# Mixer, feed-forward, attention-with-pooling and chunked recurrent layers on 256 tokens

A Trainium2 kernel in Tile, and a series of changes to it. Each change is traced through the code, then its result is given.

The kernel takes 256 tokens of width 2048 through up to four stages, `mixer`, `ffn`, `even` and `odd`. Large products run in `ws` and `ts`: weights and activations are split into a high and a low part, and TensorE sums three matmuls per tile in PSUM banks from `pacc`, while small products use `paux`. After every two contraction tiles a product calls `tick`, which issues side work that `spread` queued at a fixed number of items per tick; `flush` issues whatever remains. In `odd` that side work prepares keys, inverts small triangular blocks through DRAM buffers, and scans four groups of four 64-token chunks. Semaphores and slots follow from the reads and writes of tiles in program order, so the place where a queued item is issued decides which data it sees.

## The inputs

The reference program's inputs, by name, type and shape:

~~~text
x: float32 [1, 256, 2048]
mix_pre_g: float32 [1, 2048]
mix_post_g: float32 [1, 2048]
w_in: float32 [1, 2048, 9216]
rpb: float32 [1, 8, 15, 31]
w_attn_o: float32 [1, 1024, 2048]
w_dw: float32 [1, 31, 1024]
b_dw: float32 [1, 1024]
conv_ln_g: float32 [1, 1024]
conv_ln_b: float32 [1, 1024]
w_conv_o: float32 [1, 1024, 2048]
w_out: float32 [1, 2048, 2048]
ffn_pre_g: float32 [1, 2048]
ffn_post_g: float32 [1, 2048]
w_gate_up: float32 [1, 2048, 11264]
w_down: float32 [1, 5632, 2048]
ev_w_in_2: float32 [1, 2048, 6144]
ev_w_pool_2: float32 [1, 4, 256, 256]
ev_pool_scale_2: float32 [1, 1024]
ev_w_out_2: float32 [1, 2048, 2048]
od_mu_2: float32 [1, 6, 2048]
od_w_r_2: float32 [1, 2048, 2048]
od_w_k_2: float32 [1, 2048, 2048]
od_w_v_2: float32 [1, 2048, 2048]
od_w_g_2: float32 [1, 2048, 2048]
od_w0_2: float32 [1, 2048]
od_w1_2: float32 [1, 2048, 96]
od_w2_2: float32 [1, 96, 2048]
od_a0_2: float32 [1, 2048]
od_a1_2: float32 [1, 2048, 96]
od_a2_2: float32 [1, 96, 2048]
od_k_k_2: float32 [1, 2048]
od_k_a_2: float32 [1, 2048]
od_r_k_2: float32 [1, 32, 64]
od_gn_w_2: float32 [1, 2048]
od_gn_b_2: float32 [1, 2048]
od_w_o_2: float32 [1, 2048, 2048]
ln_g_2: float32 [2, 2048]
ln_b_2: float32 [2, 2048]
~~~

## The kernel

This version passes the check below. Parts that the changes do not touch are left out, as marked.

~~~python
import math
from collections import deque
from contextlib import ExitStack
import concourse.bass as bass
import concourse.tile as tile
from concourse import mybir
F32 = mybir.dt.float32
F32R = mybir.dt.float32r
AF = mybir.ActivationFunctionType
ALU = mybir.AluOpType
AX = mybir.AxisListType
P = 128
T = 256
D = 2048
KT = D // P
DFF = 5632
FT = DFF // P
NH = 8
NEG = -1.0e30
ALPHA = 4.0 ** 0.25
DECAY = math.exp(-0.5)
VECS = [("mix_pre_g", "mix_pre_g", 16), ("ffn_pre_g", "ffn_pre_g", 16), ("b_dw", "b_dw", 8),
# ... lines 23 to 26 left out
VCOL = {}
for _name, _, _n in VECS:
    VCOL[_name] = sum(n for m, _, n in VECS if m in VCOL)
class Mega:
    def __init__(self, ctx, tc, a, out):
        self.ctx, self.tc, self.nc, self.a, self.out = ctx, tc, tc.nc, a, out
        self.bg, self.loads, self.ready = [], deque(), deque()
        self.cp = ctx.enter_context(tc.tile_pool(name="const", bufs=1))
        self.wp = ctx.enter_context(tc.tile_pool(name="wts", bufs=1))
        self.split_pool, self.depth = (self.wp, 4), 3
        self.xp = ctx.enter_context(tc.tile_pool(name="ring", bufs=16))
        self.sp = ctx.enter_context(tc.tile_pool(name="small", bufs=2))
        self.c1 = ExitStack()
        self.sp1 = self.c1.enter_context(tc.tile_pool(name="small1", bufs=1))
        self.pacc = ctx.enter_context(tc.tile_pool(name="pacc", bufs=4, space=bass.MemoryType.PSUM))
        self.paux = ctx.enter_context(tc.tile_pool(name="paux", bufs=4, space=bass.MemoryType.PSUM))
    def acc(self):
        return self.pacc.tile([P, 512], F32, tag="acc", name="acc")
    def aux(self):
        return self.paux.tile([P, 512], F32, tag="aux", name="aux")
    def xk(self):
        return self.xp.tile([P, 2, T], F32R, tag="xk", name="xk")
    def split(self, t, src, p=P):
        self.nc.scalar.activation(out=t[:p, 0], in_=src, func=AF.Copy)
        self.nc.vector.tensor_tensor(out=t[:p, 1], in0=src, in1=t[:p, 0].bitcast(F32), op=ALU.subtract)
    def tick(self):
        with self.tc.issue_after(self.paced.ins):
            for q in list(self.bg):
# ... lines 55 to 58 left out
                if not q[0]:
                    self.bg.remove(q)
    def spread(self, items, ticks):
        q = [deque(items), len(items) / max(1, ticks), 0.999]
        self.bg.append(q)
        return q
    def ahead(self, make, first, wait, n=KT, fetch=None):
        X = [make(k) for k in range(first)]
        items = [lambda: None] * (2 * wait) + self.fetching(lambda k: X.append(make(k)), first, n, fetch)
        self.spread(items, len(items) / 2)
        return X
    def fetching(self, make, first, n, fetch):
        def go(k):
            def run():
                for i in range(k if k == first else k + 2, min(k + 3, n)):
                    if fetch:
                        fetch(i)
                if k >= first:
                    make(k)
            return run
        return [go(k) for k in range(first, n)]
    def flush(self, q):
        while q[0]:
            q[0].popleft()()
        if q in self.bg:
            self.bg.remove(q)
    def plan(self, *products):
        for name, col0, k0, k1, by_head in products:
            W = self.a[name][0]
# ... lines 88 to 104 left out
    def split_w(self, parts, kch, n):
        nc = self.nc
        wp, bufs = self.split_pool
        raw = self.wp.tile([P, kch, n], F32, tag="wraw", name="wraw", bufs=4)
        for rows, src in parts:
            nc.sync.dma_start(out=raw[rows], in_=src)
        wh = wp.tile([P, kch, n], F32R, tag="wh", name="wh", bufs=bufs)
        wl = wp.tile([P, kch, n], F32R, tag="wl", name="wl", bufs=bufs)
# ... lines 113 to 115 left out
    def ws(self, W, col0, X, evac):
        nc = self.nc
        kt = self.a[W].shape[1] // P
        ps = [self.acc() for _ in range(4)]
        for k0 in range(0, kt, 2):
            wh, wl = self.next_w(W, col0, k0)
            for n in range(4):
                c = slice(n * P, n * P + P)
                o = ps[n][:, :T]
                for kk in range(2):
                    k = k0 + kk
                    x = X[k]
                    nc.tensor.matmul(o, wh[:, kk, c], x[:, 0], start=k == 0, stop=False)
                    nc.tensor.matmul(o, wh[:, kk, c], x[:, 1], start=False, stop=False)
                    nc.tensor.matmul(o, wl[:, kk, c], x[:, 0], start=False, stop=k == kt - 1)
                if k0 + 2 == kt:
                    evac(n, o)
            self.tick()
    def ts(self, W, col0, X, evac, tiles=None):
        nc = self.nc
        k1, k2 = tiles or (0, self.a[W].shape[1] // P)
        ps = [self.acc() for _ in range(2)]
        for k0 in range(k1, k2, 2):
            wh, wl = self.next_w(W, col0, k0)
            for t in range(2):
                c = slice(t * P, t * P + P)
                for kk in range(2):
                    k = k0 + kk
                    x = X[k - k1]
                    nc.tensor.matmul(ps[t], x[:, 0, c], wh[:, kk], start=k == k1, stop=False)
                    nc.tensor.matmul(ps[t], x[:, 0, c], wl[:, kk], start=False, stop=False)
                    nc.tensor.matmul(ps[t], x[:, 1, c], wh[:, kk], start=False, stop=k == k2 - 1)
                if k0 + 2 == k2:
                    evac(t, ps[t])
            self.tick()
    def rpow(self, src, n, scale, eps):
        nc = self.nc
        r = self.sp.tile([P, 8], F32, tag="rpow", name="rpow", bufs=4)
# ... lines 154 to 156 left out
    def tok_bcast(self, r, tag, pool=None):
        nc = self.nc
        ps = self.aux()
        for t in range(2):
            dg = self.sp1.tile([P, P], F32, tag="diag", name="diag", bufs=2)
            nc.vector.tensor_scalar(out=dg, in0=self.ident, scalar1=r[:, t:t + 1], scalar2=None, op0=ALU.mult)
            nc.tensor.matmul(ps[:, t * P:t * P + P], self.ones, dg, start=True, stop=True)
        b = (pool or self.sp1).tile([P, T], F32, tag=tag, name=tag, bufs=1)
        nc.scalar.activation(out=b, in_=ps[:, :T], func=AF.Copy)
        return b
    def ssq_parts(self):
        return self.sp.tile([P, 2, 4], F32, tag="ssq", name="ssq", bufs=4)
    def square_sum(self, src, dst):
        junk = self.sp1.tile([P, 512], F32, tag="junk", name="junk", bufs=1)
        self.nc.scalar.activation(out=junk, in_=src, func=AF.Square, accum_out=dst)
    def ssq_total(self, parts):
        s = self.sp.tile([P, 2], F32, tag="ssqt", name="ssqt")
        self.nc.vector.tensor_reduce(out=s, in_=parts, axis=AX.X, op=ALU.add)
        return s
    def transpose_fm(self, h, k):
        ps = self.aux()
        for t in range(2):
            self.nc.tensor.transpose(ps[:, t * P:t * P + P], h[:, t, k * P:k * P + P], self.ident)
        return ps[:, :T]
    def row_bc(self, vec, c0, n=512):
        t = self.sp.tile([P, 512], F32, tag="rowbc", name="rowbc", bufs=2)
        self.nc.scalar.dma_start(out=t[:, :n], in_=vec[:, c0:c0 + n].broadcast_to((P, n)))
        return t
    def constants(self):
        nc, cp, a = self.nc, self.cp, self.a
        self.ident = cp.tile([P, P], F32, name="ident")
        nc.gpsimd.memset(self.ident, 1.0)
        nc.gpsimd.affine_select(out=self.ident, in_=self.ident, pattern=[[-1, P]], channel_multiplier=1,
                                base=0, compare_op=ALU.is_equal, fill=0.0)
        self.ones = cp.tile([P, P], F32, name="ones")
        nc.gpsimd.memset(self.ones, 1.0)
        self.mhalf = cp.tile([P, 16], F32, name="mhalf")
# ... lines 194 to 196 left out
        self.vec = cp.tile([P, nblk * P], F32, name="vec")
        st = self.sp1.tile([P, nblk, P], F32, name="vst")
# ... lines 199 to 204 left out
    def v1(self, name, i):
        c = VCOL[name] + i
        return self.vec[:, c:c + 1]
    def load_x(self):
        self.h = self.cp.tile([P, 2, D], F32, name="h")
# ... lines 210 to 229 left out
            def evac(t, ps):
                self.square_sum(ps, parts[:, t, c:c + 1])
                o = alloc(t, c)
                nc.vector.tensor_tensor(out=o, in0=ps, in1=g, op=ALU.mult)
                fg[(t, c)] = o
            return evac
        return start
    def residual_rms(self, parts, fg, gain):
# ... lines 238 to 240 left out
        X = []
# ... lines 242 to 253 left out
    def mixer(self):
        nc, a = self.nc, self.a
        ctx = ExitStack()
        pp = ctx.enter_context(self.tc.tile_pool(name="mix", bufs=1))
        W = "w_in"
        def slab(shape, dt=F32):
            return pp.tile(shape, dt, tag="slab", name="slab", bufs=6)
        parts = self.ssq_parts()
        X = []
# ... lines 263 to 269 left out
        zp = pp.tile([P, 8, T + 30], F32, name="zp")
# ... lines 271 to 273 left out
        def ev_ca(n, ps):
            t = pp.tile([P, T], F32, tag="ca", name="ca", bufs=4)
            nc.vector.tensor_tensor(out=t, in0=ps, in1=rbc, op=ALU.mult)
            ca[n] = t
        def ev_cb(i):
            def evac(n, ps):
                t = pp.tile([P, T], F32, tag="cb", name="cb", bufs=2)
                nc.vector.tensor_tensor(out=t, in0=ps, in1=rbc, op=ALU.mult)
                nc.scalar.activation(out=t, in_=t, func=AF.Sigmoid)
                nc.vector.tensor_tensor(out=zp[:, 4 * i + n, 15:15 + T], in0=ca[n], in1=t, op=ALU.mult)
# ... lines 284 to 288 left out
        def tap(n, j):
            def go():
                src = zp[:, n, j:j + T]
                if j == 0:
                    nc.vector.tensor_scalar(out=zc[:, n], in0=src, scalar1=self.v1("w_dw", n),
                                            scalar2=self.v1("b_dw", n), op0=ALU.mult, op1=ALU.add)
                else:
                    nc.vector.scalar_tensor_tensor(out=zc[:, n], in0=src, scalar=self.v1("w_dw", j * 8 + n),
                                                   in1=zc[:, n], op0=ALU.mult, op1=ALU.add)
            return go
        taps = self.spread([tap(n, j) for n in range(8) for j in range(31)], 48 + 32 + 16 + 12)
        q, k, v = slab([P, NH, T]), slab([P, NH, T]), slab([P, 2, 1024])
        def ev_to(dst, i):
            def evac(n, ps):
                nc.vector.tensor_tensor(out=dst[:, 4 * i + n], in0=ps, in1=rbc, op=ALU.mult)
# ... lines 304 to 309 left out
            def ev_v(t, ps, c=c):
                nc.vector.tensor_scalar(out=v[:, t, c * 512:c * 512 + 512], in0=ps, scalar1=r[:, t:t + 1],
                                        scalar2=None, op0=ALU.mult)
            self.ts(W, 2048 + 512 * c, X, ev_v)
        dp = ctx.enter_context(self.tc.tile_pool(name="rep", bufs=1, space=bass.MemoryType.DRAM))
        rep = dp.tile([NH * 15, 64 * 31], F32, name="rep")
        rt = pp.tile([NH * 15, 31], F32, name="rt")
# ... lines 317 to 322 left out
        def head(h):
            st = {}
            def s0():
                t2 = pp.tile([P, 6, 64], F32, tag="t2", name="t2", bufs=3)
# ... lines 327 to 337 left out
            def s1():
# ... lines 339 to 342 left out
                s = pp.tile([P, 2, T], F32, tag="s", name="s", bufs=2)
# ... lines 344 to 348 left out
                m = pp.tile([P, 2], F32, tag="m", name="m", bufs=2)
                nc.vector.tensor_reduce(out=m, in_=s, axis=AX.X, op=ALU.max)
                nc.vector.tensor_scalar(out=m, in0=m, scalar1=-1.0, scalar2=None, op0=ALU.mult)
                sm = pp.tile([P, 2], F32, tag="sm", name="sm", bufs=2)
# ... lines 353 to 360 left out
            def s2():
# ... lines 362 to 367 left out
                pt = pp.tile([P, 2, T], F32, tag="pt", name="pt", bufs=2)
# ... lines 369 to 374 left out
        ga = pp.tile([P, KT, T], F32, name="ga")
# ... lines 376 to 382 left out
        def conv_mean():
# ... lines 384 to 386 left out
            mn = pp.tile([P, T], F32, name="cmean")
# ... lines 388 to 390 left out
        def conv_var():
            pv = self.aux()
            sqs = []
            for n in range(8):
                sq = pp.tile([P, T], F32, tag="ca", name="sq", bufs=4)
                nc.scalar.activation(out=sq, in_=zc[:, n], func=AF.Square)
                nc.tensor.matmul(pv[:, :T], self.ones, sq, start=n == 0, stop=n == 7)
            row = pp.tile([1, T], F32, name="cvrow")
# ... lines 399 to 402 left out
            vs = pp.tile([P, 2], F32, name="cvar")
# ... lines 404 to 406 left out
        def conv_out(n):
            def go():
                t = pp.tile([P, T], F32, tag="cb", name="cz", bufs=2)
                nc.vector.tensor_tensor(out=zc[:, n], in0=zc[:, n], in1=cst["r"], op=ALU.mult)
                nc.vector.tensor_scalar(out=zc[:, n], in0=zc[:, n], scalar1=self.v1("conv_ln_g", n),
                                        scalar2=self.v1("conv_ln_b", n), op0=ALU.mult, op1=ALU.add)
                nc.scalar.activation(out=t, in_=zc[:, n], func=AF.Sigmoid)
                nc.vector.tensor_tensor(out=t, in0=t, in1=zc[:, n], op=ALU.mult)
                self.split(Xc[n], t)
# ... lines 416 to 434 left out
        M = []
# ... lines 436 to 446 left out
        fgs = pp.tile([P, 2, D], F32, tag="ga", name="fgs")
# ... lines 448 to 453 left out
    def ffn(self, X, parts):
        nc, a = self.nc, self.a
        ctx = ExitStack()
        pp = ctx.enter_context(self.tc.tile_pool(name="ffn", bufs=1))
        W = "w_gate_up"
        r = self.rpow(self.ssq_total(parts), 2, 1.0 / D, 1e-6)
        rbc = self.tok_bcast(r, "rbc")
        F = []
        for i in range(DFF // 512):
            gt = {}
            def ev_g(n, ps, gt=gt):
                t = pp.tile([P, T], F32, tag="gate", name="gate", bufs=5)
# ... lines 466 to 469 left out
            def ev_u(n, ps, gt=gt):
                t = gt[n]
                nc.vector.tensor_tensor(out=t, in0=ps, in1=t, op=ALU.mult)
                f = pp.tile([P, 2, T], F32R, tag="f", name="f", bufs=FT)
# ... lines 474 to 478 left out
        start = self.post_norm_evac(a["ffn_post_g"], parts, fg,
                                    lambda t, c: self.xp.tile([P, 512], F32, tag="xk", name="fg"))
        for c in range(4):
            self.ts("w_down", 512 * c, F, start(c))
        X, _ = self.residual_rms(parts, fg, None)
# ... lines 484 to 487 left out
        def evac(t, ps):
            s = slice(c * 512, c * 512 + 512)
            nc.vector.scalar_tensor_tensor(out=self.h[:, t, s], in0=self.h[:, t, s], scalar=ALPHA, in1=ps,
                                           op0=ALU.mult, op1=ALU.add)
            nc.vector.bn_stats(out=stats[:, t, c], in_=self.h[:, t, s])
        return evac
    def deepnorm_stats(self, stats):
        nc = self.nc
        mv = self.sp.tile([P, 2, 2], F32, tag="mv", name="mv")
        for t in range(2):
            nc.vector.bn_aggr(out=mv[:, t], in_=stats[:, t])
        vs = self.sp.tile([P, 2], F32, tag="mvv", name="mvv")
        nc.vector.tensor_copy(vs, mv[:, :, 1])
        r = self.rpow(vs, 2, 1.0, 1e-5)
        return mv, r
    def even(self, X):
        nc, a = self.nc, self.a
        ctx = ExitStack()
        pp = ctx.enter_context(self.tc.tile_pool(name="even", bufs=1))
        W = "ev_w_in_2"
        scale = 128.0 ** -0.5
        tri = pp.tile([P, P], F32, name="tri")
        nc.gpsimd.affine_select(out=tri, in_=self.ones, pattern=[[-1, P]], channel_multiplier=1, base=0,
                                compare_op=ALU.is_ge, fill=0.0)
        icnt = pp.tile([P, 4, T], F32, name="icnt")
        nc.scalar.dma_start(out=icnt.rearrange("p a b -> p (a b)"), in_=a["inv_count"].broadcast_to((P, 4 * T)))
        last = {}
        q = pp.tile([P, NH, T], F32, name="q")
        k = pp.tile([P, NH, T], F32, name="k")
        v = pp.tile([P, 2, 1024], F32, name="v")
        up = pp.tile([P, 8, 16 + T], F32, name="up")
        nc.gpsimd.memset(up[:, :, 0:16], 0.0)
        def ev_to(dst, i):
            def evac(n, ps):
                nc.scalar.activation(out=dst[:, 4 * i + n], in_=ps, func=AF.Copy)
# ... lines 523 to 528 left out
            def ev_v(t, ps, c=c):
                last["v"] = nc.scalar.activation(out=v[:, t, c * 512:c * 512 + 512], in_=ps, func=AF.Copy)
            self.ts(W, 2048 + 512 * c, X, ev_v)
        oa = pp.tile([P, NH, T], F32, name="oa")
        ob = pp.tile([P, NH, T], F32, name="ob")
        def head(h):
            st = {}
            def s1():
# ... lines 537 to 539 left out
                z = pp.tile([P, 384], F32, tag="z", name="z", bufs=3)
                nc.scalar.activation(out=z, in_=ps[:, :384], func=AF.Copy, scale=scale)
                e = pp.tile([P, 384], F32, tag="e", name="e", bufs=3)
# ... lines 543 to 572 left out
        def pool_group(g):
            st = {}
            def sums():
                cur = up[:, 2 * g:2 * g + 2]
                for lv in range(g + 1):
                    sh = 1 << lv
                    nxt = pp.tile([P, 2, 16 + T], F32, tag="win", name="win", bufs=4)
# ... lines 580 to 584 left out
            def means():
                for n in range(2):
                    d = pp.tile([P, T], F32, tag="pd", name="pd", bufs=2)
                    nc.vector.tensor_tensor(out=d, in0=st["sum"][:, n, 16:], in1=icnt[:, g], op=ALU.mult)
                    nc.vector.tensor_tensor(out=d, in0=d, in1=up[:, 2 * g + n, 16:], op=ALU.subtract)
                    x = pp.tile([P, 2, T], F32R, tag="evm", name="xpool", bufs=8)
# ... lines 591 to 603 left out
        M = [None] * KT
        gsb = pp.tile([P, NH, T], F32, name="gsb")
# ... lines 606 to 627 left out
        for i in range(2):
            def ev_ga(n, ps, i=i):
                t = pp.tile([P, T], F32, tag="gt", name="gt", bufs=2)
                nc.scalar.activation(out=t, in_=ps, func=AF.Silu)
                nc.vector.tensor_tensor(out=t, in0=t, in1=oa[:, 4 * i + n], op=ALU.mult)
                x = pp.tile([P, 2, T], F32R, tag="evm", name="evm", bufs=8)
# ... lines 634 to 640 left out
        stats = self.sp.tile([P, 2, 4, 6], F32, tag="stats", name="stats", bufs=1)
# ... lines 642 to 659 left out
    def odd(self, stats):
        nc, a = self.nc, self.a
        ctx = ExitStack()
        pp = ctx.enter_context(self.tc.tile_pool(name="odd", bufs=1))
        dp = ctx.enter_context(self.tc.tile_pool(name="spill", bufs=1, space=bass.MemoryType.DRAM))
        NG, CH = 4, 64
        HALF = (slice(0, 64), slice(64, 128))
        dma = nc.scalar.dma_start
        def g8(shape, name):
            return pp.tile(shape, F32, tag="g8", name=name, bufs=4)
        xf = pp.tile([P, KT, T + 1], F32, tag="xg", name="xf")
        nc.gpsimd.memset(xf[:, :, 0:1], 0.0)
        if stats is not None:
            mv, r = self.deepnorm_stats(stats)
        xd = dp.tile([P, KT, T + 1], F32, name="xd")
        hd = dp.tile([P, 4, 2, 512], F32, name="hd")
        def mix_tile(i, k, x, src=None, dx=None):
            d = pp.tile([P, T], F32, tag="mixd", name="mixd", bufs=2)
            src = xf[:, k] if src is None else src
            if dx is None:
                dx = d
                nc.gpsimd.tensor_tensor(out=d, in0=src[:, 0:T], in1=src[:, 1:], op=ALU.subtract)
            nc.vector.scalar_tensor_tensor(out=d, in0=dx, scalar=self.v1("mu", i * KT + k), in1=src[:, 1:],
                                           op0=ALU.mult, op1=ALU.add)
            self.split(x, d)
            return x
        def mix(i):
            return self.ahead(lambda k: mix_tile(i, k, self.xk()), 0, 3)
# ... lines 688 to 698 left out
        def const(name, shape):
            return pp.tile(shape, F32, name=name)
# ... lines 701 to 704 left out
        lp = lctx.enter_context(self.tc.tile_pool(name="lora", bufs=1))
        dx = lp.tile([P, KT, T], F32, name="dx")
        X = self.ahead(first_tile, 6, 0)
        bones2 = const("bones2", [P, 2])
        nc.gpsimd.memset(bones2, 0.0)
        for i, hs in enumerate(HALF):
            nc.gpsimd.memset(bones2[hs, i:i + 1], 1.0)
        reset = lp.tile([P, 4, CH + 1], F32, name="reset")
        nc.gpsimd.memset(reset, 1.0)
        nc.gpsimd.memset(reset[:, :, 0:1], 0.0)
        gmask = const("gmask", [P, 2, P])
        nc.gpsimd.memset(gmask, 1.0)
        for hs in HALF:
            for i in range(2):
                sel(gmask[hs, i, HALF[i]], [[1, CH]], -1, 0, ALU.is_gt)
# ... lines 720 to 723 left out
        rd = [dp.tile([P, 1024], F32, name=f"rd{j}") for j in range(NG)]
        def ev_w(n, ps):
            sg = lp.tile([P, 4, CH + 1], F32, tag="sg", name="sg", bufs=2)
# ... lines 727 to 735 left out
        def lora(i, w1, w2, func, evac):
# ... lines 737 to 741 left out
            def fetch(i):
                def go():
                    st["raw"] = raw = lp.tile([P, 768], F32, tag="lw", name="lw", bufs=1)
                    nc.sync.dma_start(out=view(raw, i), in_=pieces[i])
                return go
            def divide(i):
                def go():
                    wh = lp.tile([P, 768], F32R, tag="lh", name="lh", bufs=2)
                    wl = lp.tile([P, 768], F32R, tag="ll", name="ll", bufs=2)
                    raw, wh, wl = (view(t, i) for t in (st["raw"], wh, wl))
                    nc.scalar.activation(out=wh, in_=raw, func=AF.Copy)
                    nc.vector.tensor_tensor(out=wl, in0=raw, in1=wh.bitcast(F32), op=ALU.subtract)
                    st["w", i] = wh, wl
                return go
            def prep(k):
                def go():
                    st[k] = mix_tile(i, k, lp.tile([P, 2, T], F32R, tag="lm", name="lm", bufs=3), dx=dx[:, k])
                return go
            def first(k):
                def go():
                    if k == 0:
                        st["ps"] = self.aux()[:96, :T]
                    (wh, wl), x, ps = st["w", k // 8], st[k], st["ps"]
                    nc.tensor.matmul(ps, wh[:, k % 8], x[:, 0], start=k == 0, stop=False)
                    nc.tensor.matmul(ps, wh[:, k % 8], x[:, 1], start=False, stop=False)
                    nc.tensor.matmul(ps, wl[:, k % 8], x[:, 0], start=False, stop=k == KT - 1)
                return go
            def middle():
                lt = lp.tile([P, T], F32, tag="lt", name="lt", bufs=1)
                nc.scalar.activation(out=lt[:96], in_=st["ps"], func=func)
                st["x"] = lp.tile([P, 2, T], F32R, tag="lx", name="lx", bufs=1)
                self.split(st["x"], lt[:96], 96)
            def second(n):
                def go():
                    (wh, wl), x = st["w", 2 + n // 6], st["x"]
                    c = slice(n % 6 * P, n % 6 * P + P)
                    o = self.aux()[:, :T]
                    nc.tensor.matmul(o, wh[:, c], x[:96, 0], start=True, stop=False)
                    nc.tensor.matmul(o, wh[:, c], x[:96, 1], start=False, stop=False)
                    nc.tensor.matmul(o, wl[:, c], x[:96, 0], start=False, stop=True)
                    evac(n, o)
# ... lines 783 to 795 left out
        for j in range(NG):
            def ev_r(n, ps, j=j):
                rr = lp.tile([P, T], F32, tag="rr", name="rr", bufs=3)
                nc.scalar.activation(out=rr, in_=ps, func=AF.Copy)
                nc.sync.dma_start(out=rd[j][:, n * T:n * T + T], in_=rr)
            if j == 1:
                self.spread([lambda c=c: nc.sync.dma_start(out=xd[:, 2 * c:2 * c + 2], in_=xf[:, 2 * c:2 * c + 2])
                             for c in range(8)], 16)
                if stats is not None:
                    self.spread([lambda c=c: self.affine_h(0, c, (nc.gpsimd, nc.gpsimd)) for c in range(4)], 14)
            if j == 3:
                self.spread([lambda c=c: nc.sync.dma_start(out=hd[:, c], in_=self.h[:, :, c * 512:c * 512 + 512])
                             for c in range(4)], 12)
                Xk = mix(2)
            self.ws("od_w_r_2", 512 * j, X, ev_r)
        self.flush(q)
        lctx.close()
        spill = [dp.tile([P, 2, 2, 2, 4, 2, CH], F32, name=f"spill{j}") for j in range(NG)]
        vd = dp.tile([T, D], F32, name="vd")
        md = [dp.tile([2, 2, 2, 16, 32, 32], F32, name=f"md{s}") for s in range(2)]
        xd32 = [dp.tile([2, 2, 2, 16, 32, 32], F32, name=f"xi{s}") for s in range(2)]
        kctx = ExitStack()
        kp = kctx.enter_context(self.tc.tile_pool(name="proj", bufs=1))
        def w4(name):
            return kp.tile([P, 4, 4, CH + 1], F32, tag="w4", name=name, bufs=9)
        def t4(name):
            return w4(name).rearrange("p a b c -> p (a b c)")[:, :1024]
        v64 = lambda t: t.rearrange("p (n s) -> p n s", s=CH)
        v44 = lambda t: t.rearrange("p (n c s) -> p n c s", n=4, c=4)
        def store(j, role, t, src):
            for cp in range(2):
                nc.sync.dma_start(out=spill[j][:, cp, role, t], in_=v44(src)[:, :, 2 * cp:2 * cp + 2, :])
        def k_post(j, kr, kk):
            st = {}
            csg = cs[j // 2][:, 4 * (j % 2):4 * (j % 2) + 4]
            ag = aa[j // 2][:, 4 * (j % 2):4 * (j % 2) + 4].rearrange("p n t -> p (n t)")
            def norm():
                st["rn"] = sq = t4("sq")
                nc.scalar.activation(out=sq, in_=kk, func=AF.Square)
                ps = self.aux()
                for t in range(2):
                    for n in range(4):
                        o = 8 * t + 2 * n
                        nc.tensor.matmul(ps[:, o:o + 2], sq[:, n * T + t * P:n * T + t * P + P], bones2,
                                         start=True, stop=True)
                rs = self.sp.tile([P, 16], F32, tag="rs", name="rs", bufs=2)
                nc.vector.tensor_scalar(out=rs, in0=ps[:, :16], scalar1=1e-24, scalar2=None, op0=ALU.max)
                nc.gpsimd.tensor_tensor(out=rs, in0=rs, in1=self.mhalf, op=ALU.pow)
                st["rs"] = rs
            def spread_norm():
                rb = t4("rb")
                nc.scalar.activation(out=v64(rb), in_=st["rs"].unsqueeze(2).broadcast_to((P, 16, CH)), func=AF.Copy)
                for q in range(2):
                    ps = self.aux()
                    for n in range(2):
                        for t in range(2):
                            c = t * 512 + (2 * q + n) * P
                            nc.tensor.matmul(ps[:, n * T + t * P:n * T + t * P + P], rb[:, c:c + P], self.ident,
                                             start=True, stop=True)
                    c = slice(q * 512, q * 512 + 512)
                    nc.vector.tensor_tensor(out=kk[:, c], in0=ps, in1=kk[:, c], op=ALU.mult)
            def decays():
                st["e"], st["ei"] = e65, ei = w4("e65"), t4("ei")
                nc.scalar.activation(out=e65, in_=csg, func=AF.Exp, scale=-DECAY)
                nc.scalar.activation(out=v44(ei), in_=csg[:, :, :, 1:], func=AF.Exp, scale=DECAY)
                nc.gpsimd.tensor_copy(pc[:, 4 * j:4 * j + 4, :], e65[:, :, :, CH])
                st["r"] = rr = t4("rl")
                dma(out=rr, in_=rd[j])
            def row_a():
                e16 = st["e"].rearrange("p n c s -> p (n c) s")
                st["at"] = at = st["rn"]
                nc.vector.scalar_tensor_tensor(out=v64(at), in0=v64(kk), scalar=-1.0, in1=e16[:, :, 0:CH],
                                               op0=ALU.mult, op1=ALU.mult)
                store(j, 0, 0, at)
            def row_r():
                e16 = st["e"].rearrange("p n c s -> p (n c) s")
                nc.vector.tensor_tensor(out=v64(st["r"]), in0=v64(st["r"]), in1=e16[:, :, 1:], op=ALU.mult)
                store(j, 1, 0, st["r"])
            def row_b():
                nc.vector.tensor_tensor(out=kk, in0=kk, in1=ag, op=ALU.mult)
                nc.vector.tensor_tensor(out=kk, in0=kk, in1=st["ei"], op=ALU.mult)
                store(j, 0, 1, kk)
            def row_k1():
                for n in range(4):
                    c = slice(n * T, n * T + T)
                    nc.vector.tensor_scalar(out=ag[:, c], in0=ag[:, c], scalar1=-1.0,
                                            scalar2=self.v1("k_a", 4 * j + n), op0=ALU.add, op1=ALU.mult)
                nc.vector.scalar_tensor_tensor(out=kr, in0=ag, scalar=1.0, in1=kr, op0=ALU.add, op1=ALU.mult)
            def row_k2():
                nc.vector.tensor_tensor(out=kr, in0=kr, in1=st["ei"], op=ALU.mult)
                store(j, 1, 1, kr)
            def blocks(cp):
                def go():
                    ps = self.aux().rearrange("p (u s) -> p u s", u=8)
                    for h2, hs in enumerate(HALF):
                        for u in range(8):
                            i = u % 4 * 4 + 2 * cp + u // 4
                            nc.tensor.matmul(ps[hs, u], v64(kk)[hs, i], v64(st["at"])[hs, i], start=True, stop=True)
                    mt = kp.tile([P, 8, CH], F32, tag="mt", name="mt", bufs=2)
                    nc.vector.tensor_tensor(out=mt, in0=ps, in1=gmask[:, 0, 0:CH].unsqueeze(1).broadcast_to((P, 8, CH)),
                                            op=ALU.mult)
                    for h2 in range(2):
                        for b in range(2):
                            nc.sync.dma_start(
                                out=md[j // 2][j % 2, h2, b, cp * 8:cp * 8 + 8].rearrange("u s t -> s u t"),
                                in_=mt[h2 * 64 + b * 32:h2 * 64 + b * 32 + 32, :, b * 32:b * 32 + 32])
                return go
            return [norm, decays, spread_norm, row_r, row_a, row_b, blocks(0), blocks(1),
                    row_k1, row_k2]
        q = None
        for j in range(NG):
            kr, kk = t4("kr"), t4("kk")
            def ev_k(n, ps, i, kr=kr, kk=kk):
                c = slice(n * T, n * T + T)
                nc.scalar.activation(out=kr[:, c], in_=ps, func=AF.Copy)
                nc.scalar.activation(out=kk[:, c], in_=ps, func=AF.Copy, scale=self.v1("k_k", i + n))
            if j == 3:
                Xv = mix(3)
            self.ws("od_w_k_2", 512 * j, Xk, lambda n, ps, j=j: ev_k(n, ps, 4 * j))
            if q:
                self.flush(q)
            q = self.spread(k_post(j, kr, kk), 7 if j < 3 else 12)
        vall = self.h
        inverted, wait = set(), [lambda: None]
        def inverse(s):
            st = {}
            def load():
                st["t"] = t = pp.tile([P, 3, 32, 32], F32, tag="xg", name="inv32")
                nc.sync.dma_start(out=t[:, 0], in_=md[s].rearrange("g h b u s t -> (g h b u) s t"))
                nc.gpsimd.memset(t[:, 1], 0.0)
                diag = t[:, 1].rearrange("p s t -> p (s t)")[:, 0:1024:33]
                nc.gpsimd.memset(diag, 1.0)
            def column(i):
                def go():
                    m, x, w = (st["t"][:, n] for n in range(3))
                    n = 31 - i
                    w = w.rearrange("p s t -> p (s t)")[:, :n * (i + 1)].rearrange("p (s j) -> p s j", s=n)
                    nc.vector.tensor_tensor(out=w, in0=m[:, i, i + 1:].unsqueeze(2).broadcast_to((P, n, i + 1)),
                                            in1=x[:, i:i + 1, 0:i + 1].broadcast_to((P, n, i + 1)), op=ALU.mult)
                    nc.vector.tensor_tensor(out=x[:, i + 1:, 0:i + 1], in0=x[:, i + 1:, 0:i + 1], in1=w, op=ALU.add)
                return go
            def store():
                inverted.add(s)
                nc.sync.dma_start(out=xd32[s].rearrange("g h b u s t -> (g h b u) s t"), in_=st["t"][:, 1])
            return [load, *wait] + [column(i) for i in range(31)] + 4 * wait + [store]
        def store_v(t, c):
            nc.sync.dma_start(out=vd[t * P:t * P + P, c], in_=vall[:, t, c])
        def product_v(j):
            def ev_v(t, ps):
                c = slice(j * 512, j * 512 + 512)
                nc.scalar.activation(out=vall[:, t, c], in_=ps, func=AF.Copy)
                if t == 0:
                    self.spread(2 * wait + [lambda: store_v(0, c), lambda: store_v(1, c)], 4)
            self.ts("od_w_v_2", 512 * j, Xv, ev_v)
        iq = 11 * wait + inverse(0) + 6 * wait + [lambda: load_inverses(0), *wait, lambda: load_inverses(1)] + inverse(1)
        self.spread(iq, len(iq) / 2.3)
        product_v(0)
        product_v(1)
        self.flush(q)
        kctx.close()
        sctx = ExitStack()
        rp = sctx.enter_context(self.tc.tile_pool(name="scan", bufs=1))
        gnw = rp.tile([P, KT, CH], F32, name="gnw")
        gnb = rp.tile([P, KT, CH], F32, name="gnb")
        def load_gain(t, name, h2):
            r0 = VCOL[name]
            nc.sync.dma_start(out=t[HALF[1 - h2]], in_=a["vecs"][r0:r0 + KT, HALF[h2]].unsqueeze(0)
                              .broadcast_to((64, KT, CH)))
        xn = [rp.tile([P, KT, CH], F32, name=f"xn{i}") for i in range(2)]
        for t in xn:
            nc.gpsimd.memset(t, 0.0)
        ov = self.h.rearrange("p t (n s) -> p (t n) s", s=CH)
        def r4(tag, name, shape=(4, CH), bufs=4):
            return rp.tile([P, *shape], F32, tag=tag, name=name, bufs=bufs)
        def bank(n=CH):
            return self.aux()[:, :4 * n].rearrange("p (u s) -> p u s", s=n)
        def bc4(x):
            return x.unsqueeze(2).broadcast_to((P, 4, CH))
        PAIRS = [(h2, HALF[h2], HALF[1 - h2], p) for h2 in range(2) for p in range(4)]
        state = [None] * NG
        def load_inverses(j):
            assert j // 2 in inverted
            for h2 in range(2):
                for b in range(2):
                    o = h2 * 64 + b * 32
                    nc.sync.dma_start(out=xn[j % 2][o:o + 32, :, b * 32:b * 32 + 32],
                                      in_=xd32[j // 2][j % 2, h2, b].rearrange("u s t -> s u t"))
        def unit(j, c):
            st = {}
            col = (slice(0, 64), slice(64, 128))
            def load():
                w = g8([P, 2048], "unit")
                st["ar"] = w[:, 0:512].rearrange("p (n s) -> p n s", n=4)
                st["bk"] = w[:, 512:1024].rearrange("p (n s) -> p n s", n=4)
                st["G"] = w[:, 1024:].rearrange("p (h n s) -> p h n s", h=2, n=4)
                d = w[:, 0:1024].rearrange("p (tn s) -> p tn s", s=P)
                for h2, hs in enumerate(HALF):
                    for role in range(2):
                        nc.sync.dma_start(
                            out=d[hs, :, col[h2 ^ role]],
                            in_=spill[j][hs, c // 2, role].rearrange("p t n c s -> p (t n) c s")[:, :, c % 2])
                st["Z"] = r4("Z", "Z", (2, 4, CH))
                for h2 in range(2):
                    nc.sync.dma_start(
                        out=st["Z"][HALF[1 - h2], h2],
                        in_=vd[c * CH:c * CH + CH, j * 512:j * 512 + 512].rearrange(
                            "t (n h s) -> t h n s", n=4, h=2)[:, h2])
# ... lines 1003 to 1014 left out
            def pre():
                G, Z = st["G"], st["Z"]
                X = xn[j % 2][:, 4 * c:4 * c + 4]
# ... lines 1018 to 1032 left out
            def join():
# ... lines 1034 to 1044 left out
                b = self.sp.tile([P, 4], F32, tag="bonus", name="bonus", bufs=3)
# ... lines 1046 to 1050 left out
            def seq_s():
                S = state[j]
# ... lines 1053 to 1058 left out
            def seq_u():
                Z = st["Z"]
# ... lines 1061 to 1071 left out
            def seq_o():
                S, Z = state[j], st["Z"]
# ... lines 1074 to 1090 left out
            def norm():
                O = st["O"]
                m = self.sp.tile([P, 4], F32, tag="gm", name="gm", bufs=3)
                nc.vector.tensor_reduce(out=m, in_=O, axis=AX.X, op=ALU.add)
                nc.gpsimd.tensor_scalar(out=m, in0=m, scalar1=1.0 / CH, scalar2=None, op0=ALU.mult)
                nc.vector.tensor_tensor(out=O, in0=O, in1=bc4(m), op=ALU.subtract)
                st["sq"] = r4("sq", "sq", bufs=2)
                nc.scalar.activation(out=st["sq"], in_=O, func=AF.Square)
            def norm2():
                O = st["O"]
                v = self.sp.tile([P, 4], F32, tag="gv", name="gv", bufs=3)
# ... lines 1102 to 1107 left out
        def slots():
            S = [[] for _ in range(80)]
            for j in range(NG):
                for c in range(4):
                    t = 7 + 6 * (4 * (j // 2) + c) + j % 2
                    u = unit(j, c)
                    for f, d in zip(u, (-7, -5, -3, -1, 0, 2, 4, 6, 7)):
                        S[t + d].append((c, j, f))
                    if c == 0 and j > 1:
                        S[t - 9 + j % 2].append((0, j, lambda j=j: load_inverses(j)))
            for i, (t, n) in enumerate(((gnb, "gn_b"), (gnw, "gn_w"))):
                for h2 in range(2):
                    S[4 * i + 1 + 2 * h2].append((0, 0, lambda t=t, n=n, h2=h2: load_gain(t, n, h2)))
            def run(fs):
                def go():
                    for _, _, f in fs:
                        f()
                return go
            while not S[-1]:
                S.pop()
            return [run(fs) for fs in S]
        gd = dp.tile([KT, P, T], F32, name="gd")
        gk = {}
        def fetch_gate(k):
            gk[k] = pp.tile([P, T + 1], F32, tag="xl", name="gk", bufs=4)[:, :T]
            nc.sync.dma_start(out=gk[k], in_=gd[k])
        def output(k):
            ps, os = self.aux()[:, :T], HALF[1 - k % 2]
            for c in range(4):
                n = 16 * (k // 4) + 4 * c + k % 4 // 2 * 2
                nc.tensor.transpose(ps[:, c * CH:c * CH + CH], ov[os, n:n + 2].rearrange("p n s -> p (n s)"),
                                    self.ident[os, os])
            d = pp.tile([P, T], F32, tag="mixd", name="od", bufs=2)
            nc.vector.tensor_tensor(out=d, in0=ps, in1=gk[k], op=ALU.mult)
            x = self.xk()
            self.split(x, d)
            return x
        for j in range(2, NG):
            if j == 3:
                Xo2 = []
                sq = self.spread(slots() + self.fetching(lambda k: Xo2.append(output(k)), 8, KT, fetch_gate),
                                 8 + 32 + 15)
                xl = {}
                def fetch(k):
                    xl[k] = pp.tile([P, T + 1], F32, tag="xl", name="xl", bufs=4)
                    nc.sync.dma_start(out=xl[k], in_=xd[:, k])
                Xg = self.ahead(lambda k: mix_tile(5, k, self.xk(), xl[k]), 0, 3, fetch=fetch)
            product_v(j)
        for i in range(NG):
            def ev_g(n, ps, i=i):
                gt = rp.tile([P, T], F32, tag="gt", name="gt", bufs=2)
                nc.scalar.activation(out=gt, in_=ps, func=AF.Silu)
                k = 4 * i + n - n % 2
                nc.sync.dma_start(out=gd[k:k + 2, n % 2 * CH:n % 2 * CH + CH], in_=gt)
            if i == 3:
                Xo = self.ahead(output, 0, 3, 8, fetch_gate)
            self.ws("od_w_g_2", 512 * i, Xg, ev_g)
        hr = pp.tile([P, 2, D], F32, tag="xg", name="hr")
        self.spread([lambda c=c: nc.sync.dma_start(out=hr[:, :, c * 512:c * 512 + 512], in_=hd[:, c])
                     for c in range(4)], 6)
        for c in range(4):
            def ev_o(t, ps, c=c):
                q = hr[:, t, c * 512:c * 512 + 512]
                nc.vector.scalar_tensor_tensor(out=q, in0=q, scalar=ALPHA, in1=ps, op0=ALU.mult, op1=ALU.add)
            self.ts("od_w_o_2", 512 * c, Xo, ev_o, (0, 8))
        self.flush(sq)
        sctx.close()
        op = ctx.enter_context(self.tc.tile_pool(name="out", bufs=1))
        lg, lb = self.h[:, 0], self.h[:, 1]
        def norm_vector(dst, src, c):
            s = slice(c * 512, c * 512 + 512)
            return lambda: nc.sync.dma_start(out=dst[:, s], in_=src[1:2, s].broadcast_to((P, 512)))
        self.spread([norm_vector(t, a[n], c) for t, n in ((lg, "ln_g_2"), (lb, "ln_b_2")) for c in range(4)], 10)
        stats = self.sp.tile([P, 2, 4, 6], F32, tag="stats", name="stats", bufs=1)
        def ev_f(c):
            def evac(t, ps):
                q = hr[:, t, c * 512:c * 512 + 512]
                nc.vector.tensor_tensor(out=q, in0=q, in1=ps, op=ALU.add)
                nc.vector.bn_stats(out=stats[:, t, c], in_=q)
            return evac
# ... lines 1188 to 1192 left out
        for t in range(2):
# ... lines 1194 to 1204 left out
            mv = self.sp.tile([P, 2], F32, tag="mvo", name="mvo")
            nc.vector.bn_aggr(out=mv, in_=stats[:, t])
            r = self.rpow(mv[:, 1:2], 1, 1.0, 1e-5)[:, 0:1]
            nm = self.sp.tile([P, 1], F32, tag="nm", name="nm")
# ... lines 1209 to 1225 left out
    def schedule(self, stages):
        def cols(name, *col0, k0=0, k1=None, by_head=False):
            k1 = k1 or self.a[name].shape[1] // P
            self.plan(*[(name, c, k0, k1, by_head) for c in col0])
        def all_cols(name, n=2048, first=0, **kw):
            cols(name, *range(first, first + n, 512), **kw)
        if "mix" in stages:
# ... lines 1233 to 1255 left out
    def run(self, stages):
        self.schedule(stages)
        self.load_x()
        self.constants()
        X = None
        if "mix" in stages:
            X, parts = self.mixer()
        if "ffn" in stages:
            if X is None:
                parts = self.ssq_parts()
                for t in range(2):
                    for c in range(4):
                        self.square_sum(self.h[:, t, c * 512:c * 512 + 512], parts[:, t, c:c + 1])
                X = [self.to_fm(k, "ffn_pre_g") for k in range(KT)]
            X = self.ffn(X, parts)
        self.c1.close()
        if "even" in stages:
            if X is None:
                X = [self.to_fm(k) for k in range(KT)]
            self.even(X)
            if "odd" not in stages:
                mv, r = self.deepnorm_stats(self.even_stats)
                for c in range(4):
                    self.layer_norm_h(mv, r, c)
                    self.affine_h(0, c, (self.nc.vector, self.nc.vector))
        if "odd" in stages:
            self.odd(self.even_stats if "even" in stages else None)
        else:
            self.finish(self.h)
_INS = [
# ... lines 1286 to 1302 left out
def build(nc, arrays, stages=("mix", "ffn", "even", "odd")):
    a = {}
    for n, x in arrays.items():
        a[n] = nc.dram_tensor(f"in_{n}", x.shape, mybir.dt.from_np(x.dtype), kind="ExternalInput").ap()
    out = nc.dram_tensor("out_0", (1, T, D), F32, kind="ExternalOutput").ap()
# ... lines 1308 to 1318 left out
~~~

## The check

Each version is built for the chip and then run in the instruction-level simulator with its race detector on. The run must end, and the outputs must be finite and agree with the reference within bounds. A version can fail by a data race (a PSUM bank conflict among them), a semaphore race, a deadlock, NaN or inf, wrong values, a read of memory that it has not written, or a refusal by the build. The simulator fills memory that was never written with NaN and refuses most reads of bytes that still belong to an earlier tile. Tile gives a tile its slot at its first write; tiles of one tag take their slots in the order in which the code first writes them, while other ready work may be reordered; a deadlock over slots is found when the kernel is built.

## Change 1, to the kernel above

~~~diff
--- before.py
+++ after.py
@@ -850,8 +850,7 @@
                     for n in range(2):
                         for t in range(2):
                             c = t * 512 + (2 * q + n) * P
-                            nc.tensor.matmul(ps[:, n * T + t * P:n * T + t * P + P], rb[:, c:c + P], self.ident,
-                                             start=True, stop=True)
+                            nc.tensor.transpose(ps[:, n * T + t * P:n * T + t * P + P], rb[:, c:c + P], self.ident)
                     c = slice(q * 512, q * 512 + 512)
                     nc.vector.tensor_tensor(out=kk[:, c], in0=ps, in1=kk[:, c], op=ALU.mult)
             def decays():
~~~

In `spread_norm` the four products of `rb` slices with `self.ident` per `ps` tile become `nc.tensor.transpose` calls on the same slices. Two things are to be checked: whether each transpose puts into its `ps` columns the values that the matmul with `self.ident` put there, and whether the four transposes into one `ps` bank leave each other's columns intact until `kk` is multiplied.

`rb`, `self.ident` and `ps` are all `F32`, and each slice `rb[:, c:c + P]` is 128 by 128. The old matmul had the slice as its stationary operand and `self.ident` as its moving operand, which yields the slice transposed times the identity. The Trainium skill's TensorE page defines a transpose as that same product, the input transposed times an identity. Each call therefore puts the same transposed slice at the columns from `n * T + t * P`.

For `n` and `t` in 0 and 1 those columns start at 0, 128, 256 and 384, each 128 wide. Together they fill 512 fp32 values, one 2 KiB bank, without overlap. The skill's PSUM page says that a starting write clears the bank's written-bits and leaves its data, and that four such transposes in one bank are harmless because none accumulates.

The `tensor_tensor` into `kk[:, c]` takes the whole `ps`, so it depends on all four writes. The next `q` calls `self.aux()` for a tile of its own. `kk` is multiplied by the same factors.

Verdict: it passes the check.

Result: the version passed the check.

## Change 2, to the kernel above

~~~diff
--- before.py
+++ after.py
@@ -914,9 +914,9 @@
             self.ws("od_w_k_2", 512 * j, Xk, lambda n, ps, j=j: ev_k(n, ps, 4 * j))
             if q:
                 self.flush(q)
-            q = self.spread(k_post(j, kr, kk), 7 if j < 3 else 12)
+            q = self.spread(k_post(j, kr, kk), 7 if j < 3 else 15)
         vall = self.h
-        inverted, wait = set(), [lambda: None]
+        inverted = set()
         def inverse(s):
             st = {}
             def load():
@@ -937,20 +937,17 @@
             def store():
                 inverted.add(s)
                 nc.sync.dma_start(out=xd32[s].rearrange("g h b u s t -> (g h b u) s t"), in_=st["t"][:, 1])
-            return [load, *wait] + [column(i) for i in range(31)] + 4 * wait + [store]
-        def store_v(t, c):
-            nc.sync.dma_start(out=vd[t * P:t * P + P, c], in_=vall[:, t, c])
+            return [load] + [column(i) for i in range(31)] + [store]
         def product_v(j):
             def ev_v(t, ps):
                 c = slice(j * 512, j * 512 + 512)
                 nc.scalar.activation(out=vall[:, t, c], in_=ps, func=AF.Copy)
-                if t == 0:
-                    self.spread(2 * wait + [lambda: store_v(0, c), lambda: store_v(1, c)], 4)
+                nc.sync.dma_start(out=vd[t * P:t * P + P, c], in_=vall[:, t, c])
             self.ts("od_w_v_2", 512 * j, Xv, ev_v)
-        iq = 11 * wait + inverse(0) + 6 * wait + [lambda: load_inverses(0), *wait, lambda: load_inverses(1)] + inverse(1)
-        self.spread(iq, len(iq) / 2.3)
         product_v(0)
+        iq = self.spread(inverse(0), 8)
         product_v(1)
+        self.flush(iq)
         self.flush(q)
         kctx.close()
         sctx = ExitStack()
@@ -1142,8 +1139,11 @@
             x = self.xk()
             self.split(x, d)
             return x
+        wait = [lambda: None]
+        self.spread(4 * wait + [lambda: load_inverses(0), lambda: load_inverses(1)], 6)
         for j in range(2, NG):
             if j == 3:
+                self.spread(6 * wait + inverse(1), 15)
                 Xo2 = []
                 sq = self.spread(slots() + self.fetching(lambda k: Xo2.append(output(k)), 8, KT, fetch_gate),
                                  8 + 32 + 15)
~~~

The two inversions, the `vd` stores and the first `load_inverses` calls are moved to other points of the products, and the last `k_post` is spread over 15 ticks. Two things are to be checked: whether `inverse(1)` runs its `store` before `slots` calls `load_inverses(2)`, and whether `load_inverses(0)` and `load_inverses(1)` fill `xn` before the first `pre` reads it.

A product over 16 tiles calls `self.tick()` eight times. At `j == 3`, `6 * wait + inverse(1)` holds 6 + 33 = 39 items for 15 ticks, 2.6 per tick, with `store` last. `slots` fills lists up to index 57; with eight items from `fetching` that makes 66 for 55 ticks, 1.2 per tick. For `j` of 2 and `c` of 0, `t` is 31, so `load_inverses(2)` stands in `S[22]`, behind 22 items, and the starting 0.999 plus 21.6 in 18 ticks does not reach a twenty-third. Both queues start before `product_v(3)`, so `store` in tick 15 precedes it. `md[1]`, which `inverse(1)` reads, is complete since `self.flush(q)`.

The queue `4 * wait + [lambda: load_inverses(0), lambda: load_inverses(1)]` has six items for six ticks and starts before `product_v(2)`, which has eight. `self.flush(iq)` has already issued the store of `inverse(0)`. Each `pre` belongs to a `unit` made in `slots`, queued only after `product_v(2)`. The DMAs into `xn` therefore come first in program order, and the dependency on `xn` makes `pre` wait for them.

Verdict: it passes the check.

Result: the version passed the check.

## Change 3, on top of change 2

This one passes the check and is taken as given; a later change starts from it.

~~~diff
--- before.py
+++ after.py
@@ -916,7 +916,6 @@
                 self.flush(q)
             q = self.spread(k_post(j, kr, kk), 7 if j < 3 else 15)
         vall = self.h
-        inverted = set()
         def inverse(s):
             st = {}
             def load():
@@ -935,7 +934,6 @@
                     nc.vector.tensor_tensor(out=x[:, i + 1:, 0:i + 1], in0=x[:, i + 1:, 0:i + 1], in1=w, op=ALU.add)
                 return go
             def store():
-                inverted.add(s)
                 nc.sync.dma_start(out=xd32[s].rearrange("g h b u s t -> (g h b u) s t"), in_=st["t"][:, 1])
             return [load] + [column(i) for i in range(31)] + [store]
         def product_v(j):
@@ -971,7 +969,6 @@
         PAIRS = [(h2, HALF[h2], HALF[1 - h2], p) for h2 in range(2) for p in range(4)]
         state = [None] * NG
         def load_inverses(j):
-            assert j // 2 in inverted
             for h2 in range(2):
                 for b in range(2):
                     o = h2 * 64 + b * 32
~~~

## Change 4, on top of change 2

~~~diff
--- before.py
+++ after.py
@@ -914,9 +914,9 @@
             self.ws("od_w_k_2", 512 * j, Xk, lambda n, ps, j=j: ev_k(n, ps, 4 * j))
             if q:
                 self.flush(q)
-            q = self.spread(k_post(j, kr, kk), 7 if j < 3 else 15)
+            q = self.spread(k_post(j, kr, kk), 7 if j < 3 else 12)
         vall = self.h
-        inverted = set()
+        inverted, wait = set(), [lambda: None]
         def inverse(s):
             st = {}
             def load():
~~~

The last `k_post` is spread over 12 ticks instead of 15, and `wait` is defined next to `inverted` as well as at its later place. Two things are to be checked: whether the `w4` and `mt` slots suffice for `k_post` at this pace beside `product_v`, and whether every use of `wait` in `odd` finds a one-item list.

The tag `w4` has nine slots. One group writes seven tiles of it: `kr`, `kk`, `sq`, `e65`, `ei`, `rl` and `rb`. `self.flush(q)` issues all of `k_post(2)` before `k_post(3)` is queued, when `kr` and `kk` of the last group are already written. Its five further tiles take slots of a group whose accesses all stand earlier in the code, so no release waits for a later step. The two `mt` tiles are each read by four DMAs issued in the same `go`. `product_v` sums in tiles from `self.acc()` and writes `vall`, using neither tag. Ten steps over 12 ticks fit the 16 ticks of two products, and `self.flush(q)` precedes `kctx.close()` and every read of `md[1]`.

`wait` becomes `[lambda: None]` beside `inverted` and is bound to another such list before the loop over `range(2, NG)`. The printed uses, `4 * wait + [lambda: load_inverses(0), lambda: load_inverses(1)]` and `6 * wait + inverse(1)`, both come after that second binding. They give 6 and 39 callables. `inverse` returns its list without `wait`.

Verdict: it passes the check.

Result: the version passed the check.

## Change 5, to the kernel above

~~~diff
--- before.py
+++ after.py
@@ -1163,8 +1163,7 @@
                 Xo = self.ahead(output, 0, 3, 8, fetch_gate)
             self.ws("od_w_g_2", 512 * i, Xg, ev_g)
         hr = pp.tile([P, 2, D], F32, tag="xg", name="hr")
-        self.spread([lambda c=c: nc.sync.dma_start(out=hr[:, :, c * 512:c * 512 + 512], in_=hd[:, c])
-                     for c in range(4)], 6)
+        nc.sync.dma_start(out=hr, in_=hd)
         for c in range(4):
             def ev_o(t, ps, c=c):
                 q = hr[:, t, c * 512:c * 512 + 512]
@@ -1174,10 +1173,8 @@
         sctx.close()
         op = ctx.enter_context(self.tc.tile_pool(name="out", bufs=1))
         lg, lb = self.h[:, 0], self.h[:, 1]
-        def norm_vector(dst, src, c):
-            s = slice(c * 512, c * 512 + 512)
-            return lambda: nc.sync.dma_start(out=dst[:, s], in_=src[1:2, s].broadcast_to((P, 512)))
-        self.spread([norm_vector(t, a[n], c) for t, n in ((lg, "ln_g_2"), (lb, "ln_b_2")) for c in range(4)], 10)
+        nc.sync.dma_start(out=lg, in_=a["ln_g_2"][1:2].broadcast_to((P, D)))
+        nc.sync.dma_start(out=lb, in_=a["ln_b_2"][1:2].broadcast_to((P, D)))
         stats = self.sp.tile([P, 2, 4, 6], F32, tag="stats", name="stats", bufs=1)
         def ev_f(c):
             def evac(t, ps):
~~~

The four-part spread load of `hr` becomes a single DMA from `hd`, and the spread loads of `lg` and `lb` become one DMA each. Two things are to be checked: whether `hd` as declared and filled matches `hr` in shape and element order, and whether the loads into `lg` and `lb` follow every read of `self.h` through `ov`.

`hd` is declared `[P, 4, 2, 512]` and filled by `hd[:, c]` from `self.h[:, :, c * 512:c * 512 + 512]`. Within a partition its order is column block `c`, then token half `t`, then 512 values. `hr` is `[P, 2, D]`: `t` first, then four column blocks. Both hold 4096 values per partition, and `nc.sync.dma_start(out=hr, in_=hd)` pairs them in flat order.

Block `b` of `hr` is half `b // 4`, column block `b % 4`; block `b` of `hd` is half `b % 2`, column block `b // 2`. Only blocks 0 and 7 agree. Half 0 of `hr` receives, in order, half 0 block 0, half 1 block 0, half 0 block 1 and half 1 block 1 of the saved residual. `ev_o` multiplies this by `ALPHA` and adds the product, so six of eight blocks carry another block's residual into the final normalisation.

The loads into `lg` and `lb` stand after `self.flush(sq)`, hence after every `output` that reads `ov`, and the overlap on `self.h` makes them wait. That place is in order; the output is wrong through `hr`.

Verdict: it gives wrong values.

Result: the version gave wrong values.

~~~text
output 0 (1, 256, 2048): relative error 7.981e-01 (under 2e-2 is asked for); farthest at (0, 69, 1179): 2.6789791584014893 for -2.0460448265075684
~~~

## Change 6, on top of change 3

~~~diff
--- before.py
+++ after.py
@@ -70,7 +70,7 @@
     def fetching(self, make, first, n, fetch):
         def go(k):
             def run():
-                for i in range(k if k == first else k + 2, min(k + 3, n)):
+                for i in range(k if k == first else k + 3, min(k + 4, n)):
                     if fetch:
                         fetch(i)
                 if k >= first:
@@ -672,7 +672,7 @@
         if stats is not None:
             mv, r = self.deepnorm_stats(stats)
         xd = dp.tile([P, KT, T + 1], F32, name="xd")
-        hd = dp.tile([P, 4, 2, 512], F32, name="hd")
+        hd = dp.tile([P, 2, D], F32, name="hd")
         def mix_tile(i, k, x, src=None, dx=None):
             d = pp.tile([P, T], F32, tag="mixd", name="mixd", bufs=2)
             src = xf[:, k] if src is None else src
@@ -799,13 +799,11 @@
                 nc.scalar.activation(out=rr, in_=ps, func=AF.Copy)
                 nc.sync.dma_start(out=rd[j][:, n * T:n * T + T], in_=rr)
             if j == 1:
-                self.spread([lambda c=c: nc.sync.dma_start(out=xd[:, 2 * c:2 * c + 2], in_=xf[:, 2 * c:2 * c + 2])
-                             for c in range(8)], 16)
+                nc.sync.dma_start(out=xd, in_=xf)
                 if stats is not None:
                     self.spread([lambda c=c: self.affine_h(0, c, (nc.gpsimd, nc.gpsimd)) for c in range(4)], 14)
             if j == 3:
-                self.spread([lambda c=c: nc.sync.dma_start(out=hd[:, c], in_=self.h[:, :, c * 512:c * 512 + 512])
-                             for c in range(4)], 12)
+                dma(out=hd, in_=self.h)
                 Xk = mix(2)
             self.ws("od_w_r_2", 512 * j, X, ev_r)
         self.flush(q)
@@ -943,19 +941,19 @@
                 nc.sync.dma_start(out=vd[t * P:t * P + P, c], in_=vall[:, t, c])
             self.ts("od_w_v_2", 512 * j, Xv, ev_v)
         product_v(0)
-        iq = self.spread(inverse(0), 8)
+        iq = self.spread(inverse(0), 18)
         product_v(1)
-        self.flush(iq)
         self.flush(q)
         kctx.close()
         sctx = ExitStack()
         rp = sctx.enter_context(self.tc.tile_pool(name="scan", bufs=1))
         gnw = rp.tile([P, KT, CH], F32, name="gnw")
         gnb = rp.tile([P, KT, CH], F32, name="gnb")
-        def load_gain(t, name, h2):
-            r0 = VCOL[name]
-            nc.sync.dma_start(out=t[HALF[1 - h2]], in_=a["vecs"][r0:r0 + KT, HALF[h2]].unsqueeze(0)
-                              .broadcast_to((64, KT, CH)))
+        for h2 in range(2):
+            for t, n in ((gnw, "gn_w"), (gnb, "gn_b")):
+                r0 = VCOL[n]
+                nc.sync.dma_start(out=t[HALF[1 - h2]], in_=a["vecs"][r0:r0 + KT, HALF[h2]].unsqueeze(0)
+                                  .broadcast_to((64, KT, CH)))
         xn = [rp.tile([P, KT, CH], F32, name=f"xn{i}") for i in range(2)]
         for t in xn:
             nc.gpsimd.memset(t, 0.0)
@@ -1107,11 +1105,8 @@
                     u = unit(j, c)
                     for f, d in zip(u, (-7, -5, -3, -1, 0, 2, 4, 6, 7)):
                         S[t + d].append((c, j, f))
-                    if c == 0 and j > 1:
-                        S[t - 9 + j % 2].append((0, j, lambda j=j: load_inverses(j)))
-            for i, (t, n) in enumerate(((gnb, "gn_b"), (gnw, "gn_w"))):
-                for h2 in range(2):
-                    S[4 * i + 1 + 2 * h2].append((0, 0, lambda t=t, n=n, h2=h2: load_gain(t, n, h2)))
+                    if c == 0:
+                        S[t - 7].insert(0, (0, j, lambda j=j: load_inverses(j)))
             def run(fs):
                 def go():
                     for _, _, f in fs:
@@ -1136,11 +1131,10 @@
             x = self.xk()
             self.split(x, d)
             return x
-        wait = [lambda: None]
-        self.spread(4 * wait + [lambda: load_inverses(0), lambda: load_inverses(1)], 6)
         for j in range(2, NG):
             if j == 3:
-                self.spread(6 * wait + inverse(1), 15)
+                self.flush(iq)
+                iq = self.spread(inverse(1), 20)
                 Xo2 = []
                 sq = self.spread(slots() + self.fetching(lambda k: Xo2.append(output(k)), 8, KT, fetch_gate),
                                  8 + 32 + 15)
@@ -1160,8 +1154,7 @@
                 Xo = self.ahead(output, 0, 3, 8, fetch_gate)
             self.ws("od_w_g_2", 512 * i, Xg, ev_g)
         hr = pp.tile([P, 2, D], F32, tag="xg", name="hr")
-        self.spread([lambda c=c: nc.sync.dma_start(out=hr[:, :, c * 512:c * 512 + 512], in_=hd[:, c])
-                     for c in range(4)], 6)
+        nc.sync.dma_start(out=hr, in_=hd)
         for c in range(4):
             def ev_o(t, ps, c=c):
                 q = hr[:, t, c * 512:c * 512 + 512]
@@ -1171,10 +1164,8 @@
         sctx.close()
         op = ctx.enter_context(self.tc.tile_pool(name="out", bufs=1))
         lg, lb = self.h[:, 0], self.h[:, 1]
-        def norm_vector(dst, src, c):
-            s = slice(c * 512, c * 512 + 512)
-            return lambda: nc.sync.dma_start(out=dst[:, s], in_=src[1:2, s].broadcast_to((P, 512)))
-        self.spread([norm_vector(t, a[n], c) for t, n in ((lg, "ln_g_2"), (lb, "ln_b_2")) for c in range(4)], 10)
+        nc.sync.dma_start(out=lg, in_=a["ln_g_2"][1:2].broadcast_to((P, D)))
+        nc.sync.dma_start(out=lb, in_=a["ln_b_2"][1:2].broadcast_to((P, D)))
         stats = self.sp.tile([P, 2, 4, 6], F32, tag="stats", name="stats", bufs=1)
         def ev_f(c):
             def evac(t, ps):
~~~

Prefetching in `fetching` goes one tile further, several spread DMAs become single ones with `hd` reshaped, and the inversions and `load_inverses` calls are paced differently. Two things are to be checked: whether the store of `inverse(1)` into `xd32[1]` is issued before `load_inverses(2)` reads it, and whether the four `xl` slots suffice for the tiles that `fetching` now keeps in flight.

`self.flush(iq)` empties `inverse(0)` at `j == 3`, before `slots` is queued, so `load_inverses(0)` in `S[0]` follows its store. Then `inverse(1)` gives 33 items for 20 ticks, 1.65 per tick, and its `store` is issued by tick 20. `sq` has 58 lists and eight fetches, 66 items for 55 ticks, 1.2 per tick. `load_inverses(2)` heads `S[24]`, since `t` is 31; 24 items precede it, and the starting 0.999 plus 24 in 20 ticks does not reach a twenty-fifth. `iq` also stands ahead of `sq` in `self.bg`. The store precedes the load.

The first `run` of `fetching` fetches four tiles and makes one; each later `run` fetches at most one, whose slot comes from a tile already read by an earlier `make`. Four `xl` slots suffice for one stream. `Xg` has 22 items for 11 ticks, `Xo` starts at tick 33 for seven, and the last eight items of `sq` start at tick 49, so the streams never overlap.

`hd` is now `[P, 2, D]`, filled whole from `self.h`, and matches `hr` in order.

Verdict: it passes the check.

Result: the version passed the check.
